# Reworked tail of the expert loop: the last two experts each get their own selection and scatter, with column halves kept on separate partition halves

A Trainium2 kernel in Tile, reviewed for correctness before it was run.

## The reference

~~~python
import jax, jax.numpy as jnp
from jax import lax
import numpy as np
D_MODEL = 1024
BATCH = 1
SEQ = 256
DEPTH = 1
GRID_W = 64
CTX_LEN = 256
CONV_CH = 512
CONV_GROUPS = 8
LRU_WIDTH = 512
LRU_HEADS = 8
LRU_HEAD_DIM = LRU_WIDTH // LRU_HEADS
MIX_WIDTH = CONV_CH + LRU_WIDTH
IN_COLS = 2 * CONV_CH + 2 * LRU_WIDTH
CONV_TAPS = 31
LRU_CONV_TAPS = 4
LRU_C = 8.0
N_GROUPS = 4
EXPERTS_PER_GROUP = 8
N_EXPERTS = N_GROUPS * EXPERTS_PER_GROUP
TOP_K = 2
D_EXPERT = 1024
MOE_BLOCK = 256
EPS = 1e-6
kernel_name = "hybrid_conformer_rglru_hmoe_prefix_dit"
def rms_norm(x, g):
    xf = x.astype(jnp.float32)
    y = xf * lax.rsqrt(jnp.mean(xf * xf, axis=-1, keepdims=True) + EPS)
    return (y * g.astype(jnp.float32)).astype(x.dtype)
def layer_norm(x, g, b):
    xf = x.astype(jnp.float32)
    mu = jnp.mean(xf, axis=-1, keepdims=True)
    var = jnp.mean(jnp.square(xf - mu), axis=-1, keepdims=True)
    y = (xf - mu) * lax.rsqrt(var + EPS)
    return (y * g.astype(jnp.float32) + b.astype(jnp.float32)).astype(x.dtype)
def modulate(h, shift, scale):
    return h * (1.0 + scale) + shift
def dwconv(u, w, b, pad):
    C = u.shape[-1]
    y = lax.conv_general_dilated(u, w.astype(u.dtype)[:, None, :], window_strides=(1,),
                                 padding=[pad], dimension_numbers=("NWC", "WIO", "NWC"),
                                 feature_group_count=C)
    return y + b.astype(u.dtype)
def conformer_conv(val, gate, dw, b, ln_g, ln_b):
    u = val * jax.nn.sigmoid(gate)
    u = dwconv(u, dw, b, (CONV_TAPS // 2, CONV_TAPS // 2))
    return jax.nn.silu(layer_norm(u, ln_g, ln_b))
def rglru_coeffs(u, wa, ba, wx, bx, lam):
    B_, L, C = u.shape
    uf = u.astype(jnp.float32)
    uh = uf.reshape(B_, L, LRU_HEADS, LRU_HEAD_DIM)
    r = jax.nn.sigmoid(jnp.einsum("blhi,hij->blhj", uh, wa.astype(jnp.float32)).reshape(B_, L, C) + ba.astype(jnp.float32))
    i = jax.nn.sigmoid(jnp.einsum("blhi,hij->blhj", uh, wx.astype(jnp.float32)).reshape(B_, L, C) + bx.astype(jnp.float32))
    log_a = -LRU_C * r * jax.nn.softplus(-lam.astype(jnp.float32))
    a = jnp.exp(log_a)
    mult = jnp.sqrt(jnp.maximum(-jnp.expm1(2.0 * log_a), 1e-12))
    return a, mult * i * uf
def linear_scan(a, b, h0):
    b = b.at[:, 0].add(a[:, 0] * h0)
    def combine(left, right):
        return (left[0] * right[0], right[0] * left[1] + right[1])
    _, h = lax.associative_scan(combine, (a, b), axis=1)
    return h
def directional_scan(a, b, h0, reverse):
    if reverse:
        return jnp.flip(linear_scan(jnp.flip(a, 1), jnp.flip(b, 1), h0), 1)
    return linear_scan(a, b, h0)
def swiglu_expert(xb, w1, w3, w2):
    return (jax.nn.silu(xb @ w1) * (xb @ w3)) @ w2
def hier_moe(h, wg, bg, we, be, w1, w3, w2):
    T, D = h.shape
    hf = h.astype(jnp.float32)
    pg = jax.nn.softmax(hf @ wg.astype(jnp.float32) + bg.astype(jnp.float32), axis=-1)
    p_grp, grp = lax.top_k(pg, 1)
    p_grp, grp = p_grp[:, 0], grp[:, 0]
    le = jnp.einsum("td,dge->tge", hf, we.astype(jnp.float32)) + be.astype(jnp.float32)
    le = jnp.take_along_axis(le, grp[:, None, None], axis=1)[:, 0]
    top_p, top_i = lax.top_k(jax.nn.softmax(le, axis=-1), TOP_K)
    gates = p_grp[:, None] * top_p / jnp.sum(top_p, axis=-1, keepdims=True)
    eid = (grp[:, None] * EXPERTS_PER_GROUP + top_i).reshape(-1)
    tok = jnp.repeat(jnp.arange(T, dtype=jnp.int32), TOP_K)
    gflat = gates.reshape(-1)
    order = jnp.argsort(eid)
    e_sorted, tok_sorted, g_sorted = eid[order], tok[order], gflat[order]
    counts = jnp.bincount(eid, length=N_EXPERTS)
    padded = ((counts + MOE_BLOCK - 1) // MOE_BLOCK) * MOE_BLOCK
    start = jnp.cumsum(counts) - counts
    pend = jnp.cumsum(padded)
    pstart = pend - padded
    dest = pstart[e_sorted] + (jnp.arange(T * TOP_K) - start[e_sorted])
    n_rows = -(-(T * TOP_K) // MOE_BLOCK) * MOE_BLOCK + N_EXPERTS * MOE_BLOCK
    n_blocks = n_rows // MOE_BLOCK
    tok_buf = jnp.zeros((n_rows,), jnp.int32).at[dest].set(tok_sorted)
    gate_buf = jnp.zeros((n_rows,), h.dtype).at[dest].set(g_sorted.astype(h.dtype))
    blk_e = jnp.minimum(jnp.searchsorted(pend, jnp.arange(n_blocks) * MOE_BLOCK, side="right"), N_EXPERTS - 1)
    xb = h[tok_buf].reshape(n_blocks, MOE_BLOCK, D)
    def run(args):
        xblk, e = args
        return swiglu_expert(xblk, w1[e], w3[e], w2[e])
    yb = lax.map(run, (xb, blk_e)).reshape(n_rows, D)
    return jnp.zeros_like(h).at[tok_buf].add(yb * gate_buf[:, None])
def setup_inputs(seed: int = 0) -> dict:
    key = jax.random.key(seed)
    ks = jax.random.split(key, 32)
    f32 = jnp.float32
    def n(k, shape, s):
        return jax.random.normal(k, shape, f32) * s
    L = DEPTH
    u = jax.random.uniform(ks[20], (L, 2, LRU_WIDTH), f32, 0.9, 0.999)
    a0 = u ** (1.0 / LRU_C)
    lam = jnp.log(a0) - jnp.log1p(-a0)
    return {
        "x": n(ks[0], (BATCH, SEQ, D_MODEL), 1.0),
        "c": n(ks[1], (BATCH, D_MODEL), 1.0),
        "ctx": n(ks[2], (BATCH, CTX_LEN, D_MODEL), 1.0),
        "c_ctx": n(ks[3], (D_MODEL,), 1.0),
        "w_ada": n(ks[4], (L, D_MODEL, 6 * D_MODEL), 0.5 * D_MODEL ** -0.5),
        "b_ada": n(ks[5], (L, 6 * D_MODEL), 0.02),
        "norm1_g": 1.0 + n(ks[6], (L, D_MODEL), 0.02),
        "norm2_g": 1.0 + n(ks[7], (L, D_MODEL), 0.02),
        "w_in": n(ks[8], (L, D_MODEL, IN_COLS), D_MODEL ** -0.5),
        "conv_dw": n(ks[9], (L, CONV_TAPS, CONV_CH), CONV_TAPS ** -0.5),
        "conv_b": n(ks[10], (L, CONV_CH), 0.02),
        "conv_ln_g": 1.0 + n(ks[11], (L, CONV_CH), 0.02),
        "conv_ln_b": n(ks[12], (L, CONV_CH), 0.02),
        "lru_conv_w": n(ks[13], (L, LRU_CONV_TAPS, LRU_WIDTH), LRU_CONV_TAPS ** -0.5),
        "lru_conv_b": n(ks[14], (L, LRU_WIDTH), 0.02),
        "lru_wa": n(ks[15], (L, 2, LRU_HEADS, LRU_HEAD_DIM, LRU_HEAD_DIM), LRU_HEAD_DIM ** -0.5),
        "lru_ba": n(ks[16], (L, 2, LRU_WIDTH), 0.02),
        "lru_wx": n(ks[17], (L, 2, LRU_HEADS, LRU_HEAD_DIM, LRU_HEAD_DIM), LRU_HEAD_DIM ** -0.5),
        "lru_bx": n(ks[18], (L, 2, LRU_WIDTH), 0.02),
        "lru_lam": lam,
        "w_out": n(ks[19], (L, MIX_WIDTH, D_MODEL), MIX_WIDTH ** -0.5),
        "router_wg": n(ks[21], (L, D_MODEL, N_GROUPS), D_MODEL ** -0.5),
        "router_bg": n(ks[22], (L, N_GROUPS), 0.01),
        "router_we": n(ks[23], (L, D_MODEL, N_GROUPS, EXPERTS_PER_GROUP), D_MODEL ** -0.5),
        "router_be": n(ks[24], (L, N_GROUPS, EXPERTS_PER_GROUP), 0.01),
        "w1": n(ks[25], (L, N_EXPERTS, D_MODEL, D_EXPERT), D_MODEL ** -0.5),
        "w3": n(ks[26], (L, N_EXPERTS, D_MODEL, D_EXPERT), D_MODEL ** -0.5),
        "w2": n(ks[27], (L, N_EXPERTS, D_EXPERT, D_MODEL), D_EXPERT ** -0.5),
        "final_g": 1.0 + n(ks[28], (D_MODEL,), 0.02),
    }
def reference(x, c, ctx, c_ctx, w_ada, b_ada, norm1_g, norm2_g, w_in, conv_dw, conv_b, conv_ln_g, conv_ln_b,
              lru_conv_w, lru_conv_b, lru_wa, lru_ba, lru_wx, lru_bx, lru_lam, w_out,
              router_wg, router_bg, router_we, router_be, w1, w3, w2, final_g):
    B, S, D = x.shape
    rows = S // GRID_W
    xc = ctx
    Cc, Lw = CONV_CH, LRU_WIDTH
    for l in range(DEPTH):
        last = l == DEPTH - 1
        mod_l = (jax.nn.silu(c) @ w_ada[l] + b_ada[l])[:, None, :]
        mod_c = jax.nn.silu(c_ctx) @ w_ada[l] + b_ada[l]
        sh1, sc1, g1, sh2, sc2, g2 = jnp.split(mod_l, 6, axis=-1)
        csh1, csc1, cg1, csh2, csc2, cg2 = jnp.split(mod_c, 6, axis=-1)
        zl = modulate(rms_norm(x, norm1_g[l]), sh1, sc1) @ w_in[l]
        zc = modulate(rms_norm(xc, norm1_g[l]), csh1, csc1) @ w_in[l]
        conv_l = conformer_conv(zl[..., :Cc].reshape(B * rows, GRID_W, Cc),
                                zl[..., Cc:2 * Cc].reshape(B * rows, GRID_W, Cc),
                                conv_dw[l], conv_b[l], conv_ln_g[l], conv_ln_b[l]).reshape(B, S, Cc)
        ul = dwconv(zl[..., 2 * Cc:2 * Cc + Lw], lru_conv_w[l], lru_conv_b[l], (2, 1))
        uc = dwconv(zc[..., 2 * Cc:2 * Cc + Lw], lru_conv_w[l], lru_conv_b[l], (2, 1))
        h_lat = jnp.zeros((B, S, Lw), jnp.float32)
        h_ctx = jnp.zeros((B, uc.shape[1], Lw), jnp.float32)
        for d, reverse in enumerate((False, True)):
            ac, bc = rglru_coeffs(uc, lru_wa[l, d], lru_ba[l, d], lru_wx[l, d], lru_bx[l, d], lru_lam[l, d])
            al, bl = rglru_coeffs(ul, lru_wa[l, d], lru_ba[l, d], lru_wx[l, d], lru_bx[l, d], lru_lam[l, d])
            hc_d = directional_scan(ac, bc, jnp.zeros((B, Lw), jnp.float32), reverse)
            h0 = hc_d[:, 0] if reverse else hc_d[:, -1]
            h_lat = h_lat + directional_scan(al, bl, h0, reverse)
            if not last:
                h_ctx = h_ctx + hc_d
        lru_l = h_lat.astype(x.dtype) * jax.nn.gelu(zl[..., 2 * Cc + Lw:])
        x = x + g1 * (jnp.concatenate([conv_l, lru_l], axis=-1) @ w_out[l])
        if not last:
            conv_c = conformer_conv(zc[..., :Cc], zc[..., Cc:2 * Cc],
                                    conv_dw[l], conv_b[l], conv_ln_g[l], conv_ln_b[l])
            lru_c = h_ctx.astype(xc.dtype) * jax.nn.gelu(zc[..., 2 * Cc + Lw:])
            xc = xc + cg1 * (jnp.concatenate([conv_c, lru_c], axis=-1) @ w_out[l])
        h2 = modulate(rms_norm(x, norm2_g[l]), sh2, sc2).reshape(B * S, D)
        y2 = hier_moe(h2, router_wg[l], router_bg[l], router_we[l], router_be[l], w1[l], w3[l], w2[l])
        x = x + g2 * y2.reshape(B, S, D)
        if not last:
            hc2 = modulate(rms_norm(xc, norm2_g[l]), csh2, csc2).reshape(-1, D)
            yc2 = hier_moe(hc2, router_wg[l], router_bg[l], router_we[l], router_be[l], w1[l], w3[l], w2[l])
            xc = xc + cg2 * yc2.reshape(xc.shape)
    return rms_norm(x, final_g)
_drawn_inputs = setup_inputs
def setup_inputs(seed=0):
    import zlib
    import numpy as np
    out = dict(_drawn_inputs(seed))
    spreads = {}
    factors = {'norm1_g': 4.546,
     'norm2_g': 4.277,
     'conv_b': 8.0,
     'conv_ln_g': 8.0,
     'conv_ln_b': 8.0,
     'lru_ba': 8.0,
     'lru_bx': 8.0,
     'router_bg': 8.0,
     'router_be': 8.0,
     'final_g': 2.704}
    for name, (base, spread) in spreads.items():
        noise = np.random.default_rng([zlib.crc32(name.encode()), seed]).standard_normal(out[name].shape)
        drawn = base * np.exp(spread * noise) if base else spread * noise
        out[name] = __import__('jax').numpy.asarray(drawn.astype(out[name].dtype))
    for name, factor in factors.items():
        out[name] = (out[name] * factor).astype(out[name].dtype)
    return out
~~~

## The kernel before

This version passed the check below.

Parts that the change does not touch are left out, as marked.

~~~python
from contextlib import ExitStack
import concourse.bass as bass
import concourse.tile as tile
from concourse import mybir
from concourse._compat import with_exitstack
F32 = mybir.dt.float32
F32R = mybir.dt.float32r
I32 = mybir.dt.int32
U32 = mybir.dt.uint32
AF = mybir.ActivationFunctionType
OP = mybir.AluOpType
AX = mybir.AxisListType
D = 1024
T = 256
E = 32
CAP = 64
EPS = 1e-6
NEG = -1.0e30
SLOTS = 17
WIDE = 9
WORDER = (0, 7, 5, 2, 1, 6, 4, 3, 8)
SP = 384
TAIL = "p0 p1 s0 f0 p2 s1 f1 p3 s2 f2 s3 f3"
CUTS = ((0, 256), (256, 256), (512, 256), (768, 256))
ORDER = """
# ... lines 26 to 35 left out
VTAPS = (31, 0, 9, 31)
PC = (0, 3)
SIDE = (1, 2,)
HI, LO = "SS", "GG"
SQ = ("SGGG", "SSSS")
LNSQ = "SGSG"
XC = ("VS", "SV")
WH, WL = "SSVV", "VVGV"
MH, ML = "GGGGGSSG", "GVGVGVGG"
GL = ("GG", "GG")
OS = "0010"
ZH, ZL = "SSSS", "GGGG"
FN = "VS"
COLS = {}
# ... lines 50 to 54 left out
NSP = _n
@with_exitstack
def hybrid_layer(ctx: ExitStack, tc: tile.TileContext, sp_d, x_d, c_d, bada_d, rb_d, fg_d, gw_d,
                 wada_d, win_d, wout_d, w1_d, w3_d, w2_d, out_d):
    nc = tc.nc
    V, S, G, P = nc.vector, nc.scalar, nc.gpsimd, nc.tensor
    dma = nc.sync.dma_start
    const = ctx.enter_context(tc.tile_pool(name="const", bufs=1))
    ohp = ctx.enter_context(tc.tile_pool(name="ohp", bufs=1))
    xgp = ctx.enter_context(tc.tile_pool(name="xgp", bufs=2))
    pro = ExitStack()
    wp = pro.enter_context(tc.tile_pool(name="wp", bufs=SLOTS))
    tmp = pro.enter_context(tc.tile_pool(name="tmp", bufs=2))
    big = pro.enter_context(tc.tile_pool(name="big", bufs=1))
    psp = ctx.enter_context(tc.tile_pool(name="psp", bufs=8, space=bass.MemoryType.PSUM))
    def bank():
        return psp.tile([128, 512], F32, name="bank")
    def slot():
        return wp.tile([128, 2048], F32, name="slot")
    def xgt():
        return xgp.tile([128, 2048], F32, name="xg")
    ctx.enter_context(tc.manual_schedule())
    x1 = const.tile([128, 2, D], F32, name="x1")
    sp = big.tile([128, NSP], F32, name="sp")
# ... lines 79 to 84 left out
    bada = big.tile([48, 128], F32, name="bada")
    nc.scalar.dma_start(bada, bada_d)
    rb = const.tile([1, 36], F32, name="rb")
    nc.scalar.dma_start(rb, rb_d)
    def col(name, i=None, n=1):
        a, b = COLS[name]
        return sp[:, a:b] if i is None else sp[:, a + i:a + i + n]
    xn = const.tile([128, 2, D], F32, name="xn")
    jp = xn[:, 0, 0:128]
    G.iota(jp, pattern=[[1, 128]], base=0, channel_multiplier=-1, allow_small_or_imprecise_dtypes=True)
    ident = const.tile([128, 128], F32, name="ident")
    V.tensor_scalar(ident, jp, 0.0, None, OP.is_equal)
    tri = const.tile([128, 128], F32, name="tri")
    V.tensor_scalar(tri, jp, 0.0, None, OP.is_gt)
    ones = const.tile([128, 128], F32, name="ones")
    V.memset(ones, 1.0)
    iota2 = const.tile([128, 128], F32, name="iota2")
    G.iota(iota2, pattern=[[1, 128]], base=1, channel_multiplier=0, allow_small_or_imprecise_dtypes=True)
    iota1 = iota2[:, 0:CAP]
    iota_e = const.tile([128, E], F32, name="iota_e")
    G.iota(iota_e, pattern=[[1, E]], base=0, channel_multiplier=0, allow_small_or_imprecise_dtypes=True)
    iota_g = const.tile([128, E], F32, name="iota_g")
    G.iota(iota_g, pattern=[[1, 4], [0, 8]], base=0, channel_multiplier=0, allow_small_or_imprecise_dtypes=True)
    lgs = []
    for t in range(2):
        lg = const.tile([128, 40], F32, name=f"lg{t}")
        V.memset(lg[:, 32:40], NEG)
        lgs.append(lg)
    half = const.tile([128, 4], F32, name="half")
    V.memset(half, -0.5)
    def t512():
        return tmp.tile([128, 512], F32, name="t512", bufs=7)
    g2bc = const.tile([128, D], F32, name="g2bc")
    fgbc = const.tile([128, D], F32, name="fgbc")
    g1bc = fgbc
    cbs = [g2bc[:, ct * 376:(ct + 1) * 376].rearrange("p (r t) -> p r t", r=4) for ct in range(2)]
    cbs += [big.tile([128, 4, 94], F32, name=f"cb{ct}") for ct in (2, 3)]
# ... lines 122 to 127 left out
    def rsqrt_pow(ps, n, scale):
        ms = tmp.tile([128, 4], F32, name="ms")
        V.tensor_scalar(ms[:, 0:n], ps[:, 0:n], scale, EPS, OP.mult, OP.add)
        r = tmp.tile([128, 4], F32, name="r")
# ... lines 132 to 141 left out
    sums = tmp.tile([128, 4], F32, name="sums")
# ... lines 143 to 157 left out
    silc = big.tile([128, 8, 32], F32, name="silc")
    G.memset(silc, 0.0)
    th = const.tile([128, 16], F32, name="th")
# ... lines 161 to 165 left out
    kh = const.tile([128, 8], F32, name="kh")
    nkh = const.tile([128, 8], F32, name="nkh")
    lw = const.tile([128, 5, 8], F32, name="lw")
# ... lines 169 to 189 left out
    mod_a = const.tile([128, 2, 2, 8], F32, name="mod_a")
    g1s = const.tile([128, 2, 8], F32, name="g1s")
# ... lines 192 to 205 left out
    def load_wz(q):
# ... lines 207 to 210 left out
        return w, hi, lo
    def ada_rows(pa):
        rows = t512()
        S.copy(rows[:, 0:128], pa[:, 0:128])
# ... lines 215 to 246 left out
    def split_lo(w, hi, lo, en):
        en.tensor_tensor(lo, w, f(hi), OP.subtract)
    def load_win(c0, i):
        w = slot().rearrange("p (k n) -> p k n", k=4)
        dma(w, win_d[i * 512:(i + 1) * 512, c0:c0 + 512].rearrange("(k p) n -> p k n", p=128))
        return w
    def zproj(w, ct, n, ps=None, ks=range(8)):
        if ps is None:
            ps = bank()
# ... lines 256 to 329 left out
    def gate_act(ct, d, sq):
# ... lines 331 to 339 left out
        if sq is S:
            S.activation(a2, a, AF.Square)
        else:
            sq.tensor_tensor(a2, a, a, OP.mult)
        S.activation(ti, pi, AF.Tanh, scale=0.5, bias=hb[:, 8 + q:9 + q])
# ... lines 345 to 351 left out
    def scan(ct, d):
# ... lines 353 to 355 left out
        if d == 0:
            V.tensor_tensor_scan(v[:, T:], a[:, T:], w[:, T:], 0.0, OP.mult, OP.add)
            V.tensor_tensor_scan(hsum[:, ct], a[:, 0:T], w[:, 0:T], v[:, 511:512], OP.mult, OP.add)
        else:
            V.tensor_tensor_scan(v[:, ::-1], a[:, ::-1], w[:, ::-1], 0.0, OP.mult, OP.add)
            V.tensor_tensor(hsum[:, ct], hsum[:, ct], v[:, 0:T], OP.add)
# ... lines 362 to 370 left out
    def ypart(ct):
        if ct not in yps:
            b = bank()
            for i, c in enumerate(PC):
                yps[c] = b[:, i * T:(i + 1) * T]
        return yps[ct]
# ... lines 377 to 379 left out
    def vtap():
        ct, j = vtaps.pop(0)
        y, x, w = rows4(ypart(ct) if ct in PC else ypre[:, ct]), cbs[ct][:, :, j:j + 64], dwh[:, j * 4 + ct:j * 4 + ct + 1]
        if j == 0:
            V.tensor_scalar(y, x, w, col("convb", ct), OP.mult, OP.add)
        else:
            V.scalar_tensor_tensor(rows4(ypre[:, ct]) if j == 30 else y, x, w, y, OP.mult, OP.add)
    def stap(vec=False):
        ct, j = staps.pop(0)
        n = VTAPS[ct]
        y, x, w = rows4(ypre[:, ct]), cbs[ct][:, :, j:j + 64], dwh[:, j * 4 + ct:j * 4 + ct + 1]
        acc = rows4(g2bc[:, 752:1008]) if n else y
        if j == 0:
            S.activation(acc, x, AF.Identity, scale=w, bias=col("convb", ct))
        elif j == n:
            S.mul(acc, x, w)
        else:
            p = rows4(fgbc[:, nring[0] % 4 * T:(nring[0] % 4 + 1) * T])
            nring[0] += 1
            if vec:
                V.tensor_scalar(p, x, w, None, OP.mult)
            else:
                S.mul(p, x, w)
            G.tensor_tensor(acc, acc, p, OP.add)
        if j == 30 and n:
            (V.tensor_tensor(y, acc, rows4(ypart(ct)), OP.add) if ct in PC else G.tensor_tensor(y, y, acc, OP.add))
    ada = {}
    GATES = {1: (0, 1), 2: (2, 3)}
    asteps = [(g, k) for g in (1, 2) for k in range(8)]
    def ada_step():
        g, k = asteps.pop(0)
        if k == 0:
            ada[g] = bank()
            for j in GATES[g]:
                for m in range(4):
                    c = 16 * g + 4 * j + m
                    P.matmul(ada[g][32 * j:32 * j + 32, m * 128:(m + 1) * 128],
                             ident[0:48, c:c + 1].to_broadcast([48, 32]), bada,
                             start=m == 0, stop=False, skip_group_check=True, tile_position=(0, 32 * j))
        w = slot()
        dma(w, wada_d[k * 128:(k + 1) * 128, g * 2048:(g + 1) * 2048])
        for j in range(4):
            P.matmul(ada[g][32 * j:32 * j + 32, :], silc[:, k, :], w[:, j * 512:(j + 1) * 512],
                     start=k == 0 and j not in GATES[g], stop=k == 7, skip_group_check=True,
                     tile_position=(0, 32 * j))
    g2r = const.tile([128, 512], F32, name="g2r")
    def ada_row(g):
        rows = t512() if g == 1 else g2r
        S.copy(rows, ada[g])
        return rows
    def ada_cols(g, rows):
# ... lines 431 to 433 left out
        m = gs[:, 1] if g == 1 else const.tile([128, 8], F32, name=f"mod{g}")
# ... lines 435 to 439 left out
    def rowbc(dst, rows, j0):
        for j in range(2):
            pr = bank()
            r = 32 * (j0 + j)
            P.matmul(pr, ones[r:r + 1, :], rows[r:r + 1, :], start=True, stop=True, tile_position=(r, 0))
            S.copy(dst[:, j * 512:(j + 1) * 512], pr)
    val = {}
# ... lines 447 to 463 left out
    def mixt_split(kk):
        if OS[kk // 2] == "0":
            return
        src = hy[:, kk]
        w = (src, mixt(kk, False), mixt(kk, True))
        split_hi(*w, engines[MH[kk]])
        split_lo(*w, engines[ML[kk]])
    def ln_mean():
# ... lines 472 to 474 left out
        val["mean"] = cbs[2].rearrange("p r t -> p (r t)")[:, 0:T]
        V.tensor_scalar(val["mean"], pm[:, 0:T], 1.0 / 512, None, OP.mult)
    def ln_sub(ct, en):
        V.tensor_tensor(ypre[:, ct], ypre[:, ct], val["mean"], OP.subtract)
        val["sq", ct] = sq = g2bc[:, ct * T:(ct + 1) * T]
        if en is S:
            S.activation(sq, ypre[:, ct], AF.Square)
        else:
            en.tensor_tensor(sq, ypre[:, ct], ypre[:, ct], OP.mult)
    def ln_var():
        pv = bank()
        for ct in range(4):
            for t in range(2):
                P.matmul(pv[:, t:t + 1], val["sq", ct][:, t * 128:(t + 1) * 128], ones[:, 0:1],
                         start=ct + t == 0, stop=ct == 3 and t == 1, skip_group_check=True)
        val["rs"] = rsqrt_pow(pv, 2, 1.0 / 512)
    def ln_rows():
        val["prv"] = rsqrt_rows(val["rs"], 2)
    def ln_out(ct):
        V.tensor_tensor(ypre[:, ct], ypre[:, ct], val["prv"][:, 0:T], OP.mult)
        S.activation(ypre[:, ct], ypre[:, ct], AF.Silu, scale=col("lng", ct), bias=col("lnb", ct))
    gs = const.tile([128, 2, 8], F32, name="gs")
    gsp = const.tile([128, 2, 8], F32, name="gsp")
    g2s = gs[:, 0]
    wr = col("wr").rearrange("p (k n) -> p k n", k=8)
    wrs = big.tile([128, 8, 36], F32, name="wrs")
    cst = const.tile([128, 36], F32, name="cst")
# ... lines 502 to 507 left out
    def second():
        G.tensor_scalar(g2s, val["mod", 2], 1.0, None, OP.add)
        G.tensor_tensor(g2s, g2s, col("n2"), OP.mult)
        G.tensor_tensor(wrs, wr, g2s[:, :, None].to_broadcast([128, 8, 36]), OP.mult)
    def quads():
        pt = bank()
        for i in range(4):
            for h in range(4):
                P.matmul(pt[32 * h:32 * h + 32, i * 4:(i + 1) * 4], ident[:, i::4], gs[:, :, h::4],
                         start=i == 0, stop=i == 3, skip_group_check=True, tile_position=(0, 32 * h))
        S.copy(gsp.rearrange("p j (a i) -> p i j a", i=4), pt[:, 0:16].rearrange("p (i j a) -> p i j a", i=4, j=2))
    def router_row():
        pc = bank()
        P.matmul(pc[0:1, 0:36], ones[0:1, 0:1], rb, start=True, stop=False)
        for k in range(8):
            P.matmul(pc[0:1, 0:36], val["mod", 1][:, k:k + 1], wr[:, k], start=False, stop=k == 7)
        val["crow"] = tmp.tile([1, 36], F32, name="crow")
        S.copy(val["crow"], pc[0:1, 0:36])
    def router_rows():
        pc = bank()
        P.matmul(pc[:, 0:36], ones[0:1, :], val["crow"], start=True, stop=True)
        S.copy(cst, pc[:, 0:36])
    wo = {}
    def load_wo(kk):
        wo[kk] = w = slot()
        dma(w.rearrange("p (k n) -> p k n", k=2), wout_d[kk * 128:(kk + 2) * 128, :].rearrange("(k p) n -> p k n", p=128))
    def wo_hi(kk):
        if OS[kk // 2] == "1":
# ... lines 536 to 541 left out
    def oproj(t, h, kk):
# ... lines 543 to 545 left out
        p, done = po[t, h]
        done.append(kk)
        c, q = (kk % 2) * 1024 + h * 512, slice(t * 128, (t + 1) * 128)
        if OS[kk // 2] == "1":
            _, hi, lo = wo[kk // 2 * 2]
            passes = [(mixt(kk, i), w) for i, w in ((0, hi), (1, hi), (0, lo))]
        else:
            passes = [(hy[:, kk], wo[kk // 2 * 2])]
        for n, (m, w) in enumerate(passes):
            P.matmul(p, m[:, q], w[:, c:c + 512], start=first and n == 0,
                     stop=len(done) == 8 and n == len(passes) - 1)
    msq = const.tile([128, 2, 2], F32, name="msq")
    rstd = const.tile([128, 2], F32, name="rstd")
    posm = const.tile([128, 2, E], F32, name="posm")
    gate = const.tile([128, 2, E], F32, name="gate")
    msk = const.tile([128, 2, E], F32, name="msk")
    def resid(t, h):
        q = slice(h * 512, (h + 1) * 512)
        og = t512()
        V.tensor_tensor(og, po[t, h][0], g1bc[:, q], OP.mult)
        V.tensor_tensor(x1[:, t, q], x1[:, t, q], og, OP.add)
        S.activation(og, x1[:, t, q], AF.Square, accum_out=msq[:, t, h:h + 1])
    xks = {}
    def xtr(t, kq, cp):
        pt = bank()
        for k in range(4):
            c = (kq * 4 + k) * 128
            P.transpose(pt[:, k * 128:(k + 1) * 128], x1[:, t, c:c + 128], ident)
        xk = t512()
        cp(xk, pt)
        xks[t, kq] = xk
    def rms2(t):
        G.tensor_tensor(msq[:, t, 0:1], msq[:, t, 0:1], msq[:, t, 1:2], OP.add)
        G.tensor_scalar(msq[:, t, 0:1], msq[:, t, 0:1], 1.0 / D, EPS, OP.mult, OP.add)
        G.tensor_tensor(rstd[:, t:t + 1], msq[:, t, 0:1], half[:, 0:1], OP.pow)
        for h in range(2):
            S.mul(xn[:, t, h * 512:(h + 1) * 512], x1[:, t, h * 512:(h + 1) * 512], rstd[:, t:t + 1])
    pls = {}
    def rmm(t, kq):
# ... lines 585 to 589 left out
    def topk(t):
        lg, pl = lgs[t], pls[t]
        V.scalar_tensor_tensor(lg[:, 0:36], pl[:, 0:36], rstd[:, t:t + 1], cst, OP.mult, OP.add)
        m8 = tmp.tile([128, 8], F32, name="m8")
        i8 = tmp.tile([128, 8], U32, name="i8")
        f8 = tmp.tile([128, 8], F32, name="f8")
# ... lines 596 to 598 left out
        sc = tmp.tile([128, 8], F32, name="sc")
        pen = tmp.tile([128, E], F32, name="pen")
        V.tensor_scalar(pen, iota_g, f8[:, 0:1], NEG, OP.not_equal, OP.mult)
        V.tensor_tensor(pen, pen, lg[:, 0:32], OP.add)
        n8 = tmp.tile([128, 8], F32, name="n8")
        j8 = tmp.tile([128, 8], U32, name="j8")
        e8 = tmp.tile([128, 8], F32, name="e8")
# ... lines 606 to 608 left out
        m1 = tmp.tile([128, E], F32, name="m1")
        V.tensor_scalar(m1, iota_e, e8[:, 1:2], None, OP.is_equal)
        V.scalar_tensor_tensor(msk[:, t], iota_e, e8[:, 0:1], m1, OP.is_equal, OP.add)
        return sc, m8, n8, e8, m1
    def position(t):
        pp = bank()
        P.matmul(pp[:, 0:E], tri, msk[:, t], start=True, stop=t == 0)
        if t:
            P.matmul(pp[:, 0:E], ones, msk[:, 0], start=False, stop=True)
        V.scalar_tensor_tensor(posm[:, t], pp[:, 0:E], 1.0, msk[:, t], OP.add, OP.mult)
    def gates(t, sc, m8, n8, e8, m1):
        eg = tmp.tile([128, 4], F32, name="eg")
        V.tensor_scalar(sc[:, 0:1], m8[:, 0:1], -1.0, None, OP.mult)
        S.activation(eg, lgs[t][:, 32:36], AF.Exp, bias=sc[:, 0:1], accum_out=sc[:, 1:2])
        V.tensor_scalar(sc[:, 2:3], n8[:, 0:1], -1.0, None, OP.mult)
        S.activation(sc[:, 3:4], n8[:, 1:2], AF.Exp, bias=sc[:, 2:3])
        V.scalar_tensor_tensor(sc[:, 4:5], sc[:, 3:4], 1.0, sc[:, 1:2], OP.add, OP.mult)
        V.reciprocal(sc[:, 5:6], sc[:, 4:5])
        V.tensor_tensor(sc[:, 6:7], sc[:, 5:6], sc[:, 3:4], OP.mult)
        V.tensor_scalar(m1, m1, sc[:, 6:7], None, OP.mult)
        g0 = tmp.tile([128, E], F32, name="g0")
        V.tensor_scalar(g0, iota_e, e8[:, 0:1], sc[:, 5:6], OP.is_equal, OP.mult)
        V.tensor_tensor(gate[:, t], g0, m1, OP.add)
    def onehot(oh, t, g):
        V.tensor_tensor(oh[:, t], iota1[:, None, :].to_broadcast([128, 4, CAP]),
                        posm[:, t, g * 4:g * 4 + 4, None].to_broadcast([128, 4, CAP]), OP.is_equal)
    xg_s = {}
    def first_split(t):
        for h in range(2):
            q = slice(h * 512, (h + 1) * 512)
            w = (xn[:, t, q], r(t512()), r(t512()))
            xg_s[t, h] = w
            S.mul(w[1], x1[:, t, q], rstd[:, t:t + 1])
            split_lo(*w, engines[GL[t][h]])
    def quad(k):
        return slice(k // 4 * 512 + k % 4, k // 4 * 512 + 512, 4)
    def gather_mm(pg, i, k, oh, t):
        P.matmul(pg[:, i * 256:(i + 1) * 256], xn[:, t, quad(k)],
                 oh[:, t].rearrange("p e s -> p (e s)"), start=t + i == 0, stop=t == 1 and i == 1,
                 skip_group_check=True)
    def gather_out(xg, pg, i, k):
        if i == 0:
            S.activation(xg[:, k], pg[:, i * 256:(i + 1) * 256], AF.Identity, scale=gsp[:, 0, k:k + 1],
                         bias=gsp[:, 1, k:k + 1])
        else:
            V.tensor_scalar(xg[:, k], pg[:, i * 256:(i + 1) * 256], gsp[:, 0, k:k + 1], gsp[:, 1, k:k + 1],
                            OP.mult, OP.add)
    def gather_new(dt=F32):
        return (ohp.tile([128, 2, 4, CAP], dt, name="oh"),
                xgt().rearrange("p (k s) -> p k s", k=8))
    def first_hot(t):
        if t == 0:
            val["gn"], val["xg"] = gather_new(F32R)
        onehot(val["gn"], t, 0)
    def first_mm(t, k):
# ... lines 664 to 666 left out
        for n in (1, 2):
            P.matmul(pg[:, i * 256:(i + 1) * 256], xg_s[t, k // 4][n][:, quad(k % 4)],
                     val["gn"][:, t].rearrange("p e s -> p (e s)"), start=t + i == 0 and n == 1,
                     stop=t == 1 and i == 1 and n == 2, skip_group_check=True)
    def first_out(k):
        gather_out(val["xg"], val["pgs", k // 2], k % 2, k)
    def route(t):
        val["r", t] = topk(t)
    steps = dict(v=lambda ct: vgproj(ct, (6, 7)), l=glu, t=vtap, s=stap, i=lambda: stap(True), u=u_mm, c=u_conv, p=gate_mm,
# ... lines 676 to 678 left out
                 C=lambda ct: ln_sub(ct, engines[LNSQ[ct]]), Q=ln_var, R=ln_rows, N=ln_out, r=row, k=cols,
                 g=g1_rows, B=quads, I=wo_hi, J=wo_lo, X=mixt_split, Z=first_split, y=second, x=router_row, j=router_rows, L=load_wo, O=oproj, W=warm,
                 D=resid, Y=rms2, H=lambda t, k: xtr(t, k, S.copy if XC[t][k] == "S" else V.tensor_copy),
                 K=rmm, T=route, P=position, F=first_hot, G=first_mm, U=first_out,
                 A=lambda t: gates(t, *val["r", t]))
# ... lines 684 to 687 left out
    assert not (vtaps or staps or asteps)
    xg = val["xg"]
    sh2 = val["mod", 1]
    pro.close()
    wx = ctx.enter_context(tc.tile_pool(name="wx", bufs=1, reuse_waits="tile"))
    mo = ctx.enter_context(tc.tile_pool(name="mo", bufs=2, reuse_waits="tile"))
    turn = [0]
    def wide():
        n = WORDER[turn[0] % WIDE]
        turn[0] += 1
        return wx.tile([128, 4096], F32, name=f"wide{n}")
    for n in range(WIDE):
        wx.tile([128, 4096], F32, name=f"wide{n}")
    def pieces():
        left = [None, 0]
        def piece(n):
            if left[1] < n:
                left[:] = [wide(), 4096]
            a = 4096 - left[1]
            left[1] -= n
            return left[0][:, a:a + n]
        return piece
    def up(w_d, e, xs):
        ps = bank()
        for k4 in range(2):
            w = wide().rearrange("p (k n) -> p k n", k=4)
            dma(w, w_d[e, k4 * 512:(k4 + 1) * 512, :].rearrange("(p k) n -> p k n", p=128))
            for i in range(4):
                for h in range(2):
                    P.matmul(ps[64 * h:64 * h + 64, :], xs(k4 * 4 + i), w[:, i, h * 512:(h + 1) * 512],
                             start=k4 + i == 0, stop=k4 * 4 + i == 7, tile_position=(0, 64 * h))
        return ps
    def sel_build(e0):
        so = mo.tile([128, 2, 2, CAP], F32, name="so")
        for t in range(2):
            for i in range(2):
                V.tensor_scalar(so[:, t, i], iota1, posm[:, t, e0 + i:e0 + i + 1],
                                gate[:, t, e0 + i:e0 + i + 1], OP.is_equal, OP.mult)
        return so
    def sel_turn(so):
        pt = bank()
        for t in range(2):
            P.transpose(pt[:, t * 128:(t + 1) * 128], so[:, t].rearrange("p e s -> p (e s)"), ident)
        st = mo.tile([128, 256], F32, name="st")
        S.copy(st, pt[:, 0:256])
        return st
    def scatter_mm(st, yy, t, h):
        pz = bank()
        P.matmul(pz, st[:, t * 128:(t + 1) * 128], yy[:, h * 512:(h + 1) * 512], start=True, stop=True)
        return pz
    def scatter_add(pz, t, h):
        q = slice(h * 512, (h + 1) * 512)
        V.tensor_tensor(x1[:, t, q], x1[:, t, q], pz, OP.add)
    TH = ((0, 0), (0, 1), (1, 0), (1, 1))
    fmi = const.tile([1, 1], I32, name="fmi")
    def rest(base):
        pcs = mo.tile([128, 2, E], F32, name="pcs", bufs=1)
        V.tensor_scalar(pcs, posm, -float(base), None, OP.add)
        with tc.For_i(0, E) as ev:
            pc = mo.tile([128, 2, 2], F32, name="pc", bufs=1)
            V.tensor_copy(pc[:, :, 0:1], pcs[:, :, bass.ds(ev, 1)])
            V.tensor_copy(pc[:, :, 1:2], gate[:, :, bass.ds(ev, 1)])
            aux = wide()
            oh = aux[:, 0:256].rearrange("p (t s) -> p t s", t=2)
            so = aux[:, 256:512].rearrange("p (t s) -> p t s", t=2)
            st = aux[:, 512:768]
            for t in range(2):
                V.tensor_scalar(oh[:, t], iota2, pc[:, t, 0:1], None, OP.is_equal)
                V.tensor_scalar(so[:, t], oh[:, t], pc[:, t, 1:2], None, OP.mult)
            xg, gg, gt = (aux[:, (i + 1) * 1024:(i + 2) * 1024] for i in range(3))
            xg, gt = (v.rearrange("p (k s) -> p k s", k=8) for v in (xg, gt))
            yy = wide()[:, 0:1024]
            for k in range(8):
                pg = bank()
                for t in range(2):
                    P.matmul(pg[:, 0:128], xn[:, t, k * 128:(k + 1) * 128], oh[:, t], start=t == 0, stop=t == 1)
                V.tensor_scalar(xg[:, k], pg[:, 0:128], g2s[:, k:k + 1], sh2[:, k:k + 1], OP.mult, OP.add)
            def prod(w_d, xs):
                ps = [bank(), bank()]
                for k4 in range(2):
                    w = wide().rearrange("p (k n) -> p k n", k=4)
                    dma(w, w_d[bass.ds(ev, 1), k4 * 512:(k4 + 1) * 512, :].rearrange("o (k p) n -> p (o k) n", p=128))
                    for i in range(4):
                        for h in range(2):
                            P.matmul(ps[h], xs[:, k4 * 4 + i], w[:, i, h * 512:(h + 1) * 512],
                                     start=k4 + i == 0, stop=k4 * 4 + i == 7)
                return ps
            pa = prod(w1_d, xg)
            for h in range(2):
                S.activation(gg[:, h * 512:(h + 1) * 512], pa[h], AF.Silu)
            pb = prod(w3_d, xg)
            for h in range(2):
                q = slice(h * 512, (h + 1) * 512)
                V.tensor_tensor(gg[:, q], gg[:, q], pb[h], OP.mult)
                pt = bank()
                for j in range(4):
                    P.transpose(pt[:, j * 128:(j + 1) * 128], gg[:, h * 512 + j * 128:h * 512 + (j + 1) * 128], ident)
                V.tensor_copy(gt[:, h * 4:h * 4 + 4], pt.rearrange("p (k s) -> p k s", k=4))
            py = prod(w2_d, gt)
            pt = bank()
            for t in range(2):
                P.transpose(pt[:, t * 128:(t + 1) * 128], so[:, t], ident)
            V.tensor_copy(st, pt[:, 0:256])
            for h in range(2):
                q = slice(h * 512, (h + 1) * 512)
                V.tensor_tensor(yy[:, q], py[h], g2bc[:, q], OP.mult)
                for t in range(2):
                    pz = bank()
                    P.matmul(pz, st[:, t * 128:(t + 1) * 128], yy[:, q], start=True, stop=True)
                    V.tensor_tensor(x1[:, t, q], x1[:, t, q], pz, OP.add)
    for e in range(E - 1):
        xs = lambda k: xg[:, k, (e % 4) * CAP:(e % 4 + 1) * CAP]
        if e % 2 == 0:
            so = sel_build(e)
        gat = e % 2 == 1 and e // 4 < E // 4 - 1
        if gat and e % 4 == 1:
            noh, nxg = gather_new()
            onehot(noh, 0, e // 4 + 1)
            onehot(noh, 1, e // 4 + 1)
        pa = up(w1_d, e, xs)
        sl = mo.tile([128, 512], F32, name="sl", bufs=1)
        S.activation(sl, pa, AF.Silu)
        if e == 0:
            rowbc(g2bc, g2r, 2)
        if e % 2 == 0:
            st = sel_turn(so)
        pb = up(w3_d, e, xs)
        gg = sl
        V.tensor_tensor(gg, sl, pb, OP.mult)
        pzs = []
        k0 = (e % 4) // 2 * 4
        if gat:
            pgs = [bank(), bank()]
            for k in range(3):
                for t in range(2):
                    gather_mm(pgs[k // 2], k % 2, k0 + k, noh, t)
            for k in range(2):
                gather_out(nxg, pgs[0], k, k0 + k)
        elif e % 2 == 0 and e:
            for n in range(3):
                pzs.append(scatter_mm(*prev, *TH[n]))
                if n < 2:
                    scatter_add(pzs[n], *TH[n])
        pt = bank()
        for j in range(4):
            P.transpose(pt[:, j * 128:(j + 1) * 128], gg[:, quad(j)], ident)
        gt = mo.tile([128, 4, 128], F32, name="gt", bufs=1)
        V.tensor_copy(gt[:, 0:2], pt[:, 0:256])
        S.copy(gt[:, 2:4], pt[:, 256:512])
        if gat:
            for t in range(2):
                gather_mm(pgs[1], 1, k0 + 3, noh, t)
            for k in range(2, 4):
                gather_out(nxg, pgs[1], k % 2, k0 + k)
        elif pzs:
            pzs.append(scatter_mm(*prev, *TH[3]))
            for n in range(2, 4):
                scatter_add(pzs[n], *TH[n])
        gts = lambda f: gt[:, f % 4, 64 * (f // 4):64 * (f // 4) + 64]
        py = up(w2_d, e, gts)
        if e % 2 == 0:
            yy = mo.tile([128, D], F32, name="yy", bufs=1)
        for h in range(2):
            o = (e % 2) * 64
            V.tensor_tensor(yy[o:o + 64, h * 512:(h + 1) * 512], py[64 * h:64 * h + 64, :],
                            g2bc[64 * h:64 * h + 64, h * 512:(h + 1) * 512], OP.mult)
        if e % 2 == 1:
            prev = (st, yy)
        if e % 4 == 3:
            xg = nxg
        if e == 1:
            fmx = mo.tile([128, 1], F32, name="fmx")
            V.tensor_reduce(fmx, posm.rearrange("p t e -> p (t e)"), AX.X, OP.max)
            fpt = bank()
            P.transpose(fpt[0:1, 0:128], fmx, ident)
            fmr = mo.tile([1, 1], F32, name="fmr")
            V.tensor_reduce(fmr, fpt[0:1, 0:128], AX.X, OP.max)
            V.tensor_copy(fmi, fmr)
        if e == 2:
            nmax = nc.values_load(fmi[0:1, 0:1], min_val=0, max_val=T)
        if e == 2:
            dma(fgbc[0:1, :], fg_d)
            for j in range(2):
                pr = bank()
                P.matmul(pr, ones[0:1, :], fgbc[0:1, j * 512:(j + 1) * 512], start=True, stop=True)
                S.copy(fgbc[:, j * 512:(j + 1) * 512], pr)
    n_cut = len(CUTS)
    ms = mo.tile([128, 2, n_cut + 1], F32, name="ms", bufs=1)
    ots = xgt().rearrange("p (t d) -> p t d", t=2)
    sqr = mo.tile([128, 256], F32, name="sqr", bufs=1)
    piece = pieces()
    e = E - 1
    def up_half(w_d, b):
        ps = bank()
        for k4 in range(2):
            w = piece(2048).rearrange("p (k n) -> p k n", k=4)
            dma(w, w_d[e, k4 * 512:(k4 + 1) * 512, b * 512:(b + 1) * 512].rearrange("(p i) n -> p i n", p=128))
            for i in range(4):
                for h in range(2):
                    P.matmul(ps[64 * h:64 * h + 64, 0:256], xg[:, k4 * 4 + i, 3 * CAP:],
                             w[:, i, h * 256:(h + 1) * 256], start=k4 + i == 0, stop=k4 * 4 + i == 7,
                             tile_position=(0, 64 * h))
        return ps
    gls = {}
    def gate_half(b, pb):
        V.tensor_tensor(gls[b], gls[b], pb[:, 0:256], OP.mult)
    def turn_half(b):
        pt = bank()
        for j in range(2):
            P.transpose(pt[:, j * 128:(j + 1) * 128], gls[b][:, j * 128:(j + 1) * 128], ident)
        V.tensor_copy(gl[:, b * 256:b * 256 + 128], pt[:, 0:128])
        S.copy(gl[:, b * 256 + 128:b * 256 + 256], pt[:, 128:256])
    def glT(f):
        c = (f // 4) * 256 + (f % 2) * 128 + (f % 4) // 2 * 64
        return gl[:, c:c + 64]
    gl = mo.tile([128, 4, 128], F32, name="gt", bufs=1).rearrange("p j s -> p (j s)")
    gsl = mo.tile([128, 512], F32, name="sl", bufs=1)
    for b in range(2):
        pa = up_half(w1_d, b)
        gls[b] = gsl[:, b * 256:(b + 1) * 256]
        S.activation(gls[b], pa[:, 0:256], AF.Silu)
        if b:
            turn_half(0)
        pb = up_half(w3_d, b)
        gate_half(b, pb)
    pys = [bank() for _ in CUTS]
    def down(i, f, w):
        n = CUTS[i][1]
        for h in range(2):
            P.matmul(pys[i][64 * h:64 * h + 64, 0:n // 2], glT(f), w[:, h * n // 2:(h + 1) * n // 2],
                     start=f == 0, stop=f == 7, tile_position=(0, 64 * h))
    for f2 in range(2):
        w = piece(2048).rearrange("p (k n) -> p k n", k=2)
        for f in range(2):
            dma(w[:, f], w2_d[e, (f2 * 2 + f) * 128:(f2 * 2 + f + 1) * 128, :])
            for i, (c0, n) in enumerate(CUTS):
                down(i, f2 * 2 + f, w[:, f, c0:c0 + n])
        if f2 == 0:
            turn_half(1)
    def part(i):
        c0, n = CUTS[i]
        w = piece(4 * n).rearrange("p (k n) -> p k n", n=n)
        dma(w, w2_d[e, 512:1024, c0:c0 + n].rearrange("(k p) n -> p k n", p=128))
        for f in range(4):
            down(i, 4 + f, w[:, f])
    def part_out(i):
        c0, n = CUTS[i]
        for h in range(2):
            q = slice(c0 + h * n // 2, c0 + (h + 1) * n // 2)
            V.tensor_tensor(yy[64:128, q], pys[i][64 * h:64 * h + 64, 0:n // 2], g2bc[64 * h:64 * h + 64, q],
                            OP.mult)
    def spread(i):
        c0, n = CUTS[i]
        pz = []
        for t in range(2):
            pz.append(bank())
            P.matmul(pz[t][:, 0:n], st[:, t * 128:(t + 1) * 128], yy[:, c0:c0 + n], start=True, stop=True)
        return pz
    def finish(i, pz):
        c0, n = CUTS[i]
        q = slice(c0, c0 + n)
        last = i == n_cut - 1
        for t in range(2):
            V.tensor_tensor(x1[:, t, q], x1[:, t, q], pz[t][:, 0:n], OP.add)
            S.activation(sqr[:, 0:n], x1[:, t, q], AF.Square, accum_out=ms[:, t, i:i + 1])
            if not last:
                G.tensor_tensor(ots[:, t, q], x1[:, t, q], fgbc[:, q], OP.mult)
        if last:
            for t in range(2):
                V.tensor_reduce(ms[:, t, n_cut:], ms[:, t, 0:i], AX.X, OP.add)
                V.tensor_scalar(ms[:, t, n_cut:], ms[:, t, n_cut:], 1.0 / D, EPS, OP.mult, OP.add)
            for t in range(2):
                V.scalar_tensor_tensor(ms[:, t, 0:1], ms[:, t, i:i + 1], 1.0 / D, ms[:, t, n_cut:], OP.mult, OP.add)
                G.tensor_tensor(ms[:, t, n_cut:], ms[:, t, 0:1], half[:, 0:1], OP.pow)
            for t in range(2):
                V.tensor_tensor(ots[:, t, q], x1[:, t, q], fgbc[:, q], OP.mult)
    pzs = {}
    for w in TAIL.split():
        i = int(w[1])
        if w[0] == "p":
            part(i)
            part_out(i)
        elif w[0] == "s":
            pzs[i] = spread(i)
        else:
            finish(i, pzs[i])
    for t in range(2):
        rms = ms[:, t, n_cut:]
        S.mul(ots[:, t, 0:SP], ots[:, t, 0:SP], rms)
        V.tensor_scalar(ots[:, t, SP:], ots[:, t, SP:], rms, None, OP.mult)
        (nc.sync, nc.scalar)[t].dma_start(out_d[t * 128:(t + 1) * 128, :], ots[:, t])
    def final():
        for t in range(2):
            m = mo.tile([128, 2], F32, name="m")
            ot = wide()[:, 0:D]
            S.activation(ot, x1[:, t], AF.Square, accum_out=m[:, 0:1])
            V.tensor_scalar(m[:, 0:1], m[:, 0:1], 1.0 / D, EPS, OP.mult, OP.add)
            G.tensor_tensor(m[:, 1:2], m[:, 0:1], half[:, 0:1], OP.pow)
            V.scalar_tensor_tensor(ot, x1[:, t], m[:, 1:2], fgbc, OP.mult, OP.mult)
            dma(out_d[t * 128:(t + 1) * 128, :], ot)
    with tc.If(nmax > CAP):
        rest(CAP)
        with tc.If(nmax > CAP + 128):
            rest(CAP + 128)
        final()
def kernel(**inputs):
# ... lines 994 to 1019 left out
    for name, a in arrays.items():
        feed[f"in_{name}_dram"] = np.ascontiguousarray(a)
        args.append(nc.dram_tensor(f"in_{name}_dram", a.shape, F32, kind="ExternalInput").ap())
    out = nc.dram_tensor("out_0_dram", (T, D), F32, kind="ExternalOutput").ap()
# ... lines 1024 to 1028 left out
~~~

## The change

The last pair of experts no longer shares one scatter. Each of the two builds its selection matrix twice, once per partition half, so the two column halves of its output can stay on the partitions where the down projection leaves them. Expert 30 is then scattered while the last expert's first weights are in use, and the last expert needs one multiply per column cut, with the gate rows repacked into `g2r`. The first up projection of the last expert becomes one whole-bank accumulation, and the final norm statistics are computed for both token tiles in one instruction each.

~~~diff
--- before.py
+++ after.py
@@ -716,14 +716,13 @@
                 for h in range(2):
                     P.matmul(ps[64 * h:64 * h + 64, :], xs(k4 * 4 + i), w[:, i, h * 512:(h + 1) * 512],
                              start=k4 + i == 0, stop=k4 * 4 + i == 7, tile_position=(0, 64 * h))
         return ps
-    def sel_build(e0):
+    def sel_build(*es):
         so = mo.tile([128, 2, 2, CAP], F32, name="so")
         for t in range(2):
-            for i in range(2):
-                V.tensor_scalar(so[:, t, i], iota1, posm[:, t, e0 + i:e0 + i + 1],
-                                gate[:, t, e0 + i:e0 + i + 1], OP.is_equal, OP.mult)
+            for i, e in enumerate(es):
+                V.tensor_scalar(so[:, t, i], iota1, posm[:, t, e:e + 1], gate[:, t, e:e + 1], OP.is_equal, OP.mult)
         return so
     def sel_turn(so):
         pt = bank()
         for t in range(2):
@@ -797,9 +796,9 @@
                     V.tensor_tensor(x1[:, t, q], x1[:, t, q], pz, OP.add)
     for e in range(E - 1):
         xs = lambda k: xg[:, k, (e % 4) * CAP:(e % 4 + 1) * CAP]
         if e % 2 == 0:
-            so = sel_build(e)
+            so = sel_build(e, e + 1) if e < E - 2 else sel_build(e, e)
         gat = e % 2 == 1 and e // 4 < E // 4 - 1
         if gat and e % 4 == 1:
             noh, nxg = gather_new()
             onehot(noh, 0, e // 4 + 1)
@@ -847,9 +846,9 @@
         py = up(w2_d, e, gts)
         if e % 2 == 0:
             yy = mo.tile([128, D], F32, name="yy", bufs=1)
         for h in range(2):
-            o = (e % 2) * 64
+            o = (e % 2) * 64 if e < E - 2 else 64 * h
             V.tensor_tensor(yy[o:o + 64, h * 512:(h + 1) * 512], py[64 * h:64 * h + 64, :],
                             g2bc[64 * h:64 * h + 64, h * 512:(h + 1) * 512], OP.mult)
         if e % 2 == 1:
             prev = (st, yy)
@@ -876,8 +875,13 @@
     ots = xgt().rearrange("p (t d) -> p t d", t=2)
     sqr = mo.tile([128, 256], F32, name="sqr", bufs=1)
     piece = pieces()
     e = E - 1
+    so = sel_build(e, e)
+    g2q = g2r.rearrange("p (i c) -> p i c", c=128)
+    for h in range(2):
+        o = slice(64 * h, 64 * h + 64)
+        V.tensor_copy(g2q[o], g2bc[o].rearrange("p (i h c) -> p i h c", h=2, c=128)[:, :, h])
     def up_half(w_d, b):
         ps = bank()
         for k4 in range(2):
             w = piece(2048).rearrange("p (k n) -> p k n", k=4)
@@ -887,8 +891,27 @@
                     P.matmul(ps[64 * h:64 * h + 64, 0:256], xg[:, k4 * 4 + i, 3 * CAP:],
                              w[:, i, h * 256:(h + 1) * 256], start=k4 + i == 0, stop=k4 * 4 + i == 7,
                              tile_position=(0, 64 * h))
         return ps
+    def up_whole(w_d):
+        ps = bank()
+        for k4 in range(2):
+            w = wide().rearrange("p (k n) -> p k n", k=4)
+            dma(w, w_d[e, k4 * 512:(k4 + 1) * 512, :].rearrange("(p k) n -> p k n", p=128))
+            for i in range(4):
+                for b in range(2):
+                    for h in range(2):
+                        c = b * 512 + h * 256
+                        P.matmul(ps[64 * h:64 * h + 64, b * 256:(b + 1) * 256], xg[:, k4 * 4 + i, 3 * CAP:],
+                                 w[:, i, c:c + 256], start=k4 + i + b == 0, stop=k4 * 4 + i == 7 and b == 1,
+                                 skip_group_check=True, tile_position=(0, 64 * h))
+        return ps
+    def scatter_last_but_one(t):
+        for h in range(2):
+            q, o = slice(h * 512, (h + 1) * 512), slice(64 * h, 64 * h + 64)
+            pz = bank()
+            P.matmul(pz, st[o, t * 128:(t + 1) * 128], yy[o, q], start=True, stop=True, tile_position=(64 * h, 0))
+            V.tensor_tensor(x1[:, t, q], x1[:, t, q], pz, OP.add)
     gls = {}
     def gate_half(b, pb):
         V.tensor_tensor(gls[b], gls[b], pb[:, 0:256], OP.mult)
     def turn_half(b):
@@ -901,16 +924,19 @@
         c = (f // 4) * 256 + (f % 2) * 128 + (f % 4) // 2 * 64
         return gl[:, c:c + 64]
     gl = mo.tile([128, 4, 128], F32, name="gt", bufs=1).rearrange("p j s -> p (j s)")
     gsl = mo.tile([128, 512], F32, name="sl", bufs=1)
+    pa = up_whole(w1_d)
+    S.activation(gsl, pa, AF.Silu)
+    for t in range(2):
+        scatter_last_but_one(t)
+    st = sel_turn(so)
     for b in range(2):
-        pa = up_half(w1_d, b)
         gls[b] = gsl[:, b * 256:(b + 1) * 256]
-        S.activation(gls[b], pa[:, 0:256], AF.Silu)
-        if b:
-            turn_half(0)
         pb = up_half(w3_d, b)
         gate_half(b, pb)
+        if b == 0:
+            turn_half(0)
     pys = [bank() for _ in CUTS]
     def down(i, f, w):
         n = CUTS[i][1]
         for h in range(2):
@@ -929,39 +955,36 @@
         w = piece(4 * n).rearrange("p (k n) -> p k n", n=n)
         dma(w, w2_d[e, 512:1024, c0:c0 + n].rearrange("(k p) n -> p k n", p=128))
         for f in range(4):
             down(i, 4 + f, w[:, f])
+    yyl = mo.tile([128, D], F32, name="yy", bufs=1)[:, 0:512].rearrange("p (i c) -> p i c", c=128)
     def part_out(i):
-        c0, n = CUTS[i]
-        for h in range(2):
-            q = slice(c0 + h * n // 2, c0 + (h + 1) * n // 2)
-            V.tensor_tensor(yy[64:128, q], pys[i][64 * h:64 * h + 64, 0:n // 2], g2bc[64 * h:64 * h + 64, q],
-                            OP.mult)
+        V.tensor_tensor(yyl[:, i], pys[i][:, 0:128], g2q[:, i], OP.mult)
     def spread(i):
-        c0, n = CUTS[i]
-        pz = []
+        pz = [bank(), bank()]
         for t in range(2):
-            pz.append(bank())
-            P.matmul(pz[t][:, 0:n], st[:, t * 128:(t + 1) * 128], yy[:, c0:c0 + n], start=True, stop=True)
+            for h in range(2):
+                o = slice(64 * h, 64 * h + 64)
+                P.matmul(pz[h][:, t * 128:(t + 1) * 128], st[o, t * 128:(t + 1) * 128], yyl[o, i],
+                         start=t == 0, stop=t == 1, skip_group_check=True, tile_position=(64 * h, 0))
         return pz
     def finish(i, pz):
         c0, n = CUTS[i]
         q = slice(c0, c0 + n)
         last = i == n_cut - 1
+        for h in range(2):
+            c = slice(c0 + 128 * h, c0 + 128 * h + 128)
+            V.tensor_tensor(x1[:, :, c], x1[:, :, c], pz[h][:, 0:256].rearrange("p (t c) -> p t c", t=2), OP.add)
         for t in range(2):
-            V.tensor_tensor(x1[:, t, q], x1[:, t, q], pz[t][:, 0:n], OP.add)
             S.activation(sqr[:, 0:n], x1[:, t, q], AF.Square, accum_out=ms[:, t, i:i + 1])
             if not last:
                 G.tensor_tensor(ots[:, t, q], x1[:, t, q], fgbc[:, q], OP.mult)
         if last:
-            for t in range(2):
-                V.tensor_reduce(ms[:, t, n_cut:], ms[:, t, 0:i], AX.X, OP.add)
-                V.tensor_scalar(ms[:, t, n_cut:], ms[:, t, n_cut:], 1.0 / D, EPS, OP.mult, OP.add)
-            for t in range(2):
-                V.scalar_tensor_tensor(ms[:, t, 0:1], ms[:, t, i:i + 1], 1.0 / D, ms[:, t, n_cut:], OP.mult, OP.add)
-                G.tensor_tensor(ms[:, t, n_cut:], ms[:, t, 0:1], half[:, 0:1], OP.pow)
-            for t in range(2):
-                V.tensor_tensor(ots[:, t, q], x1[:, t, q], fgbc[:, q], OP.mult)
+            V.tensor_reduce(ms[:, :, n_cut:], ms[:, :, 0:i], AX.X, OP.add)
+            V.tensor_scalar(ms[:, :, n_cut:], ms[:, :, n_cut:], 1.0 / D, EPS, OP.mult, OP.add)
+            V.scalar_tensor_tensor(ms[:, :, 0:1], ms[:, :, i:i + 1], 1.0 / D, ms[:, :, n_cut:], OP.mult, OP.add)
+            G.tensor_tensor(ms[:, :, n_cut:], ms[:, :, 0:1], half[:, 0:2, None], OP.pow)
+            V.tensor_tensor(ots[:, :, q], x1[:, :, q], fgbc[:, None, q].to_broadcast([128, 2, n]), OP.mult)
     pzs = {}
     for w in TAIL.split():
         i = int(w[1])
         if w[0] == "p":
~~~

## The check

The check is the build for the chip, then a run in the instruction-level simulator with its race detector on. The run must end, and the outputs must be finite and agree with the reference within bounds. The ways it can end:

A. it passes
B. a data race: two accesses to the same memory (SBUF, PSUM or DRAM) that nothing orders, a PSUM bank conflict among them
C. a semaphore race: a wait that different increments can meet, or an increment or clear that is not ordered with a wait and can change what the wait sees
D. deadlock or hang: instructions wait on each other for ever, whether the build finds the cycle, the simulator stops, or the run times out
E. NaN or inf turns up in an output or on the way
F. wrong values: finite, but they differ from the reference by more than the check allows
G. a read of memory that was never written or still holds another tile's data, or an access out of bounds
H. the build refuses the kernel: no space, an operand or instruction that the hardware rules do not allow, or a check of the builder such as low-precision accumulation
I. the chip stops the program with an error

## The review, before the run

The change is confined to experts 30 and 31, the tail and the closing norm.

**Expert 30.** `sel_build(e, e)` puts expert 30's selection in both halves of `so`, so after `sel_turn` rows 0–63 and 64–127 of `st` are equal.
- `o = ... else 64 * h` writes `yy[0:64, 0:512]` and `yy[64:128, 512:1024]`. The other two quarters of this tile stay unwritten.
- `scatter_last_but_one` reads only `yy[o, q]`, the two written quarters, with `st[o, ...]` at `tile_position=(64 * h, 0)`. No NaN is read.
- `prev` still holds the pair 28/29 and is consumed at e=30, before the new `yy` is first written.

**Names and slots.** `scatter_last_but_one` reads `st` when called, before `st = sel_turn(so)` rebinds it, and `spread` runs after. The loop variable `e` inside `sel_build` is local.
- `so` and `st` have two slots each. Expert 31 takes those of expert 28, whose PE readers are earlier in the program.
- `yyl` takes the single `yy` slot. The PE reads of the old tile precede the V additions into `x1`, and those precede `part_out(0)` on V.

**`g2r` as `g2q`.** Its shown late reader is `rowbc(g2bc, g2r, 2)` at e=0. `rest` uses `g2bc`. The view `(i h c)` with c=128 picks column 256i+128h+c for partition half h, which is what `pys[i][64h:, 0:128]` holds.

**`up_whole`, the place of least trust.** Four matmuls share one bank per k step, and `start=k4 + i + b == 0` is set only for b=0.
- By the Trainium skill's PSUM page, a start clears the written bits over the whole bank, on the quadrants it writes. Here h=0 clears partitions 0–63 and h=1 clears 64–127.
- Both starts are issued before any b=1 write, because h is the inner loop. The b=1 halves therefore find clear bits, overwrite, then accumulate.
- Columns `b * 512 + h * 256` land where the two `up_half` calls put them, so `glT` stays right: hidden index b·512+h·256+j·128+p equals f·128+p.
- The row order `(p k)` matches `quad`.

**`spread`.** `pz[h]` takes only row tile 64h, so row tiles never share a bank. The TensorE page's requirement that the row position match the operands' start partitions holds, since `st[o]` and `yyl[o, i]` both start at 64h. t=0 starts the bank and t=1 overwrites columns 128–255. Columns 0–255 are all written before `finish` reads them.

**Bank count.** Numbering from the e=30 output bank: py 0, pa 1, four pz 2–5, pt 6, pb 7, `turn_half(0)` 0, pb 1, pys 2–5, `turn_half(1)` 6, then spreads 7,0 / 1,2 / 3,4 / 5,6. Banks 2–5 held `pys[0..3]`. The s1 spread needs bank 2 after p0, s2 needs 3 and 4 after p1 and p2, and s3 needs 5 after p3. `TAIL` gives that order, so there is no slot cycle.

**Weights.** `up_whole` takes two wide tiles, two `up_half` calls take two, and w2 takes two. The total is six as before, and the `piece` state is not disturbed.

**Engine order.** `turn_half(0)` now directly follows `gate_half(0)`. PE waits on V, and V waits on the earlier `pb` and on the Silu of `pa`. The transposes see the multiplied values.

**Closing norm.** `ms[:, :, 0:i]` is [128,2,3] reduced to [128,2,1]. The old call used the same kept dimension in two dimensions. `half[:, 0:2, None]` is [128,2,1] and all −0.5. The broadcast of `fgbc[:, None, q]` follows the form in `onehot`. The sum is (m0+m1+m2)/D+EPS+m3/D, unchanged. Each V instruction has at most one PSUM operand.

**Space and numerics.** No new tags or sizes appear. All added arithmetic is fp32, and only the order of two additions into `x1` changes.

The remaining doubt is a builder rule on the three-dimensional reduce or on a 64-row tile with 128 columns.

A 0.89, B 0.02, C 0.005, D 0.015, E 0.005, F 0.025, G 0.015, H 0.02, I 0.005

Forecast: A

## The result

The version passed the check. It also gave the right result on a Trainium2 chip.

## Which parts matter

Each of these was run through the same check:

- the change without its part at lines 891 to 913 (from `gls = {}`) of the kernel before: gave wrong values ("output 0 (1, 256, 1024): relative error 1.403e-01 (under 2e-2 is asked for); farthest at (0, 58, 551): -8.489599227905273 for 9.313485145568848")
- the change without its part at lines 933 to 944 (from `def part_out(i):`) of the kernel before: read memory that it had not written, or went out of bounds ("RuntimeError: Attempt to read data for sbuf tensor yy_4708 (id: 489) accessed memory that's potentially conflicting with /   - yy_4533 (line 848, id: 470)")

## Why

The riskiest place is the half-written `yy` of expert 30. With `o = (e % 2) * 64 if e < E - 2 else 64 * h`, the tile gets rows 0–63 only in columns 0–511 and rows 64–127 only in columns 512–1023. Two quarters are never written. The only reader is `scatter_last_but_one`, through `yy[o, q]` with matching `o` and `q`, so it touches exactly the two written quarters.

The run with the old `part_out` and `spread` put back decides this. The old `spread` reads `yy[:, c0:c0 + n]` on all 128 rows, while the old `part_out` fills only rows 64–127. By reading the code, cut 2 is then the first to take rows 0–63 of columns 512–767, which expert 30 never wrote. The simulator refused such a read, naming bytes of `yy_4708` as "potentially conflicting with" `yy_4533` of line 848, an earlier `yy` of the loop. The new code writes `yyl[:, i]` on all rows and reads `yyl[o, i]`, so nothing unwritten is read.

The second place is which selection serves which output. `scatter_last_but_one` is called while `st` is still expert 30's, and `st = sel_turn(so)` rebinds it before any `spread`. The run without the part from `gls = {}` drops both calls. Expert 30 is then never added to `x1`, and expert 31 is scattered with expert 30's selection. The result was a relative error of 1.403e-01, so the check does see these two losses together; neither was run alone.

The third place is `up_whole`, where two column halves `b` share one bank. `start=k4 + i + b == 0` holds only for b=0, once for each `h`. The Trainium skill's PSUM page says that a start clears the written bits of the whole bank on the quadrants it writes. Both starts come before any b=1 matmul, so the b=1 columns find clear bits, overwrite once and then accumulate. Had b=1 also started, it would have cleared the bits of b=0, and the next k step would have overwritten the first term. That slip was not run.

The fourth place is `spread`. `pz[h]` takes only row tile `64 * h`, and t=0 and t=1 use separate columns of one bank, with a start only at t=0. Had the banks been chosen by `t`, two row tiles could have been writing one bank at the same time, which the same page lists as a collision. That slip was not run either.

Layouts agree with numbers. `pys[i][64h:64h+64, 0:128]` holds columns 256i+128h+c, `g2q` holds `g2bc` at the same columns on the same rows, and `finish` adds `pz[h]` at `c0 + 128 * h`. This relies on every cut being 256 wide, which `CUTS` gives.

Reuse is ordered too. The PE reads of the old `yy` come before the first write of `yyl`, in `part_out(0)`. Expert 31's `st` takes one of two slots: that of the pair 28/29, last read in the scatter at e=30, or that of expert 30, last read in `scatter_last_but_one`. Both reads come earlier in the program. The spreads come after the `part_out` calls whose banks they may take, by the order in `TAIL`.

The passing run covers the batched norm lines together with everything else, and nothing isolates them. Nothing shown says whether `nmax > CAP` was true, so the `rest` branch may not have been exercised. Any gain in speed is not shown.

## On a chip

One point worth checking on the chip is the concurrent row tiles of TensorE, since the Trainium skill's PSUM page says that two row tiles writing one bank and quadrant at the same time raise an error or give silently wrong sums on hardware. The code keeps the row tiles in separate banks (`pz[h]`), and the chip run gave the right result. Whether that run took the overflow branch is not shown.

## The review in hindsight

The forecast was right. The deciding step was the coverage argument: "The other two quarters of this tile stay unwritten", followed by the finding that `scatter_last_but_one` reads only the two written ones. The run with the old `part_out` and `spread` failed on exactly such a read.

Noting that `st` is read before `st = sel_turn(so)` was the other step that mattered. Removing those calls, with the rest of that part, gave wrong values; their order alone was not tested.

The place named as least trusted, `up_whole`, was argued correctly from the start flags, but no run isolates it. The bank count numbers the slots in strict rotation, which no line of the code states. The conclusion does not need it: in the order of `TAIL`, at most four of the eight banks hold unread results at any spread, its own two included.

## What to carry to other kernels

When a tile is written only in part, list the written rectangles and hold every reader against them, including readers left over from the old layout. When a name such as `st` is rebound, place each reader before or after the rebinding. When several accumulation groups that are open at once share a PSUM bank and quadrant, check that the groups use separate columns and that every start there comes before the first write of the other groups, and give different row tiles that could write the same quadrant at the same time different banks.
